# A change to a kernel

A Trainium2 kernel in Tile for eight cores. Each change is traced through the code before it is run; then its result is given, and at the end why.

## The inputs

From the reference program:

~~~python
D_MODEL = 1024
BATCH = 1
SEQ = 512
DEPTH = 2
HEAD_DIM = 64
N_HEADS = D_MODEL // HEAD_DIM
N_MIXERS = 2
N_RWKV = (DEPTH + 1) // 2
N_FOX = DEPTH // 2
RWKV_DECAY_LORA = 64
RWKV_AAA_LORA = 64
RWKV_GATE_LORA = 128
GN_EPS = 64e-5
Q_BLOCK = 128
N_EXPERTS = 16
N_GROUPS = 4
EXPERTS_PER_GROUP = N_EXPERTS // N_GROUPS
TOP_K = 2
D_EXPERT = 512
EXPERT_BLOCK = 128
LN_EPS = 1e-5
ALPHA = (2 * DEPTH) ** 0.25
BETA = (8 * DEPTH) ** -0.25
kernel_name = "hybrid_rwkv7_fox_sharedrouter_moe_deepnorm"
_drawn_inputs = setup_float32
def setup_float32(seed: int = 0) -> dict:
    key = jax.random.key(0)
    ks = jax.random.split(key, 32)
    D, H, N, L_A, L_B = D_MODEL, N_HEADS, HEAD_DIM, N_RWKV, N_FOX
    nrm = lambda i, shape, sc: jax.random.normal(ks[i], shape, jnp.float32) * sc
    unif = lambda i, shape: jax.random.uniform(ks[i], shape, jnp.float32)
    inv = D ** -0.5
    v_cols = jnp.concatenate([jnp.ones((2 * D,)), jnp.full((D,), BETA), jnp.ones((H,))]).astype(jnp.float32)
    return {
        "x": nrm(0, (BATCH, SEQ, D), 1.0),
        "rw_mix": unif(1, (L_A, 6, D)),
        "rw_wr": nrm(2, (L_A, D, D), inv),
        "rw_wk": nrm(3, (L_A, D, D), inv),
        "rw_wv": nrm(4, (L_A, D, D), inv * BETA),
        "rw_wo": nrm(5, (L_A, D, D), inv * BETA),
        "rw_w0": -6.0 + 5.0 * unif(6, (L_A, D)),
        "rw_w1": nrm(7, (L_A, D, RWKV_DECAY_LORA), inv),
        "rw_w2": nrm(8, (L_A, RWKV_DECAY_LORA, D), 0.1 * RWKV_DECAY_LORA ** -0.5),
        "rw_a0": nrm(9, (L_A, D), 0.1),
        "rw_a1": nrm(10, (L_A, D, RWKV_AAA_LORA), inv),
        "rw_a2": nrm(11, (L_A, RWKV_AAA_LORA, D), 0.1 * RWKV_AAA_LORA ** -0.5),
        "rw_g1": nrm(12, (L_A, D, RWKV_GATE_LORA), inv),
        "rw_g2": nrm(13, (L_A, RWKV_GATE_LORA, D), RWKV_GATE_LORA ** -0.5),
        "rw_kk": 0.85 + nrm(14, (L_A, D), 0.05),
        "rw_ka": 1.0 + nrm(15, (L_A, D), 0.05),
        "rw_rk": nrm(16, (L_A, H, N), 0.1),
        "rw_gn_g": 1.0 + nrm(17, (L_A, D), 0.02),
        "rw_gn_b": nrm(18, (L_A, D), 0.02),
        "fx_w_in": nrm(19, (L_B, D, 3 * D + H), inv) * v_cols,
        "fx_b_f": 3.0 + nrm(20, (L_B, H), 0.5),
        "fx_wo": nrm(21, (L_B, D, D), inv * BETA),
        "router_w": nrm(22, (D, N_EXPERTS), inv),
        "router_bias": nrm(23, (N_EXPERTS,), 0.01),
        "moe_w_gate": nrm(24, (DEPTH, N_EXPERTS, D, D_EXPERT), inv * BETA),
        "moe_w_up": nrm(25, (DEPTH, N_EXPERTS, D, D_EXPERT), inv * BETA),
        "moe_w_down": nrm(26, (DEPTH, N_EXPERTS, D_EXPERT, D), D_EXPERT ** -0.5 * BETA),
        "ln_g": 1.0 + nrm(27, (DEPTH, 2, D), 0.02),
        "ln_b": nrm(28, (DEPTH, 2, D), 0.02),
    }
def setup_float32(seed=0):
    import zlib
    import numpy as np
    out = dict(_drawn_inputs(seed))
    spreads = {}
    factors = {'rw_w1': 8.0,
     'rw_w2': 8.0,
     'rw_a0': 5.776,
     'rw_a1': 6.151,
     'rw_a2': 6.462,
     'rw_kk': 5.909,
     'rw_ka': 5.362,
     'rw_rk': 2.668,
     'rw_gn_g': 71.776,
     'rw_gn_b': 69.248,
     'fx_b_f': 32.328,
     'router_bias': 16.482}
    for name, (base, spread) in spreads.items():
        noise = np.random.default_rng([zlib.crc32(name.encode()), seed]).standard_normal(out[name].shape)
        drawn = base * np.exp(spread * noise) if base else spread * noise
        out[name] = __import__('jax').numpy.asarray(drawn.astype(out[name].dtype))
    for name, factor in factors.items():
        out[name] = (out[name] * factor).astype(out[name].dtype)
    return out
def setup_inputs():
    return {k: jnp.asarray(v).astype(jnp.bfloat16) for k, v in setup_float32(0).items()}
~~~

## The kernel

This version passes the check below. Parts that the changes do not touch are left out, as marked.

~~~python
import math
from contextlib import ExitStack
import numpy as np
import ml_dtypes
from concourse import mybir
import concourse.bass as bass
from concourse.kernels.custom_comms.mesh import tile_mesh_allgather_device, tile_mesh_alltoall_device
DBG = {}
DBGON = False
BF = mybir.dt.bfloat16
F32 = mybir.dt.float32
ALU = mybir.AluOpType
# ... lines 13 to 20 left out
def input_shard_spec():
    return {
        "x": (None, ALL8, None),
        "rw_wr": (None, None, ALL8),
        "rw_wk": (None, None, ALL8),
        "rw_wv": (None, None, ALL8),
        "rw_w0": (None, ALL8),
        "rw_w2": (None, None, ALL8),
        "rw_a0": (None, ALL8),
        "rw_a2": (None, None, ALL8),
        "rw_g2": (None, None, ALL8),
        "rw_kk": (None, ALL8),
        "rw_ka": (None, ALL8),
# ... lines 34 to 36 left out
    }
def _consts():
    i = np.arange(128)
    cols = {}
    parts = []
    pos = 0
    def add(name, a):
        nonlocal pos
        cols[name] = (pos, pos + a.shape[1])
        pos += a.shape[1]
        parts.append(a.astype(np.float32))
    up_strict = (i[:, None] < i[None, :]) * 1.0
    up_incl = (i[:, None] <= i[None, :]) * 1.0
    low1 = ((i[:, None] // 2 == i[None, :] // 2) & (i[:, None] > i[None, :])) * 1.0
    add("nups", -up_strict)
    add("xlow", -low1)
    add("xup", low1.T + np.eye(128))
    add("upi", up_incl)
    add("mask2", np.concatenate([up_strict, up_incl], 1))
    for b in (2, 4, 8, 16, 32, 64):
        ev = np.array([j for j in range(128) if (j // b) % 2 == 0])
        add("lv%d" % b, ((i[:, None] // b == ev[None, :] // b + 1) | (i[:, None] == ev[None, :])) * 1.0)
    add("hsel", np.stack([(i < 64) * 1.0, (i >= 64) * 1.0], 1))
    blk = i[:, None] // 64 == i[None, :] // 64
    add("cent", np.eye(128) - blk / 64.0)
    add("tri64", (blk & up_incl.astype(bool)) * 1.0)
    add("ntri64", (blk & up_incl.astype(bool)) * -1.0)
    add("ones64", blk * 1.0)
    add("c65", (i[:, None] % 64 == 0) * np.full((1, 8), 65.0))
    add("iota", np.broadcast_to(np.arange(1, 65)[None, :], (128, 64)))
    add("iotar", np.broadcast_to(65 - np.arange(1, 65)[None, :], (128, 64)))
    add("nbig", np.eye(128) * -30000.0)
    add("ones", np.ones((128, 128)))
    ea = np.float32(ml_dtypes.bfloat16(ALPHA))
    add("ea", np.eye(128) * ea)
    add("eb", np.eye(128) * (ALPHA - ea))
    add("negT", np.where(i[:, None] <= i[None, :], 0.0, -30000.0))
    add("neg", np.where(i[:, None] >= i[None, :], 0.0, -30000.0))
    return np.concatenate(parts, 1).astype(ml_dtypes.bfloat16), cols
def _eye():
    return np.concatenate([np.eye(128), np.stack([np.arange(128) < 64, np.arange(128) >= 64], 1) * 1.0, np.tile(np.arange(8)[None, :] > 0, (128, 1)) * 1.0], 1).astype(ml_dtypes.bfloat16)
def _consts32():
    i = np.arange(128)
    pair = ((i[:, None] % 64) == (i[None, :] % 64)) * 0.5
    return np.concatenate([pair, pair * np.where(i[:, None] < 64, 1.0, -1.0)], 1).astype(np.float32)
def kernel(tc, ins, outs):
    nc = tc.nc
    V, S, P, T, SP = nc.vector, nc.scalar, nc.gpsimd, nc.tensor, nc.sync
    out = outs[0]
    mm = T.matmul
    with tc.sbuf_pool(name="w", bufs=1) as wp, ExitStack() as es:
        def sb(shape, dt, name):
            return wp.tile(shape, dt, name=name)
        rp_cm = tc.sbuf_pool(name="r", bufs=1)
        rp = rp_cm.__enter__()
        pp_cm = tc.psum_pool(name="pr", bufs=4)
        pools = [pp_cm.__enter__()]
        def sr(shape, dt, name):
            return rp.tile(shape, dt, name=name)
        def ps(shape, dt=F32, name="ps", tag="ps"):
            return pools[-1].tile(shape, dt, name=name, tag=tag, bufs=2 if tag == "fl" else None)
        def dbg(name, tile_, shape, dt):
            if not DBGON:
                return
            d = nc.dram_tensor("dbg_" + name, list(shape), dt)
            SP.dma_start(out=d[tuple(slice(None) for _ in shape)], in_=tile_[:])
            DBG["dbg_" + name] = 1
        es.enter_context(tc.manual_schedule(engines={mybir.EngineType.SP}))
        cnp, cc = _consts()
        cdram = nc.inline_tensor(cnp, name="cbf")
        c32dram = nc.inline_tensor(_consts32(), name="cf32")
        e0dram = nc.inline_tensor(_eye(), name="ceye")
        C = sb([128, cnp.shape[1]], BF, "C")
        C32 = sb([128, 256], F32, "C32")
        E0 = sb([128, 138], BF, "E0")
        def c_(name):
            a, b = cc[name]
            return C[:, a:b]
        eye = E0[:, 0:128]
        hsel = E0[:, 128:130]
# ... lines 117 to 127 stand in the diff
        SP.dma_start(out=mix[:], in_=ins["rw_mix"][0].rearrange("j (p k) -> p j k", p=128))
        w1 = sr([128, 8, 64], BF, "w1")
        a1 = sr([128, 8, 64], BF, "a1")
        g1 = sr([128, 8, 128], BF, "g1")
        SP.dma_start(out=w1[:], in_=ins["rw_w1"][0].rearrange("(p k) n -> p k n", p=128))
        SP.dma_start(out=a1[:], in_=ins["rw_a1"][0].rearrange("(p k) n -> p k n", p=128))
        wk = sr([128, 8, 128], BF, "wk")
        wr = sr([128, 8, 128], BF, "wr")
        wv = sr([128, 8, 128], BF, "wv")
# ... lines 137 to 142 stand in the diff
        ET_ = mybir.EngineType
        ms_cm = tc.manual_schedule()
        ms_cm.__enter__()
        nhalf = sb([128, 8], F32, "nhalf")
        P.memset(nhalf[:], -0.5)
        epsc = sb([128, 1], F32, "epsc")
        P.memset(epsc[:], LN_EPS)
        zero = sr([128, 128], BF, "zero")
        P.memset(zero[:], 0.0)
        gneps = sr([128, 1], F32, "gneps")
        P.memset(gneps[:], GN_EPS)
        rst = sr([128, 4, 129], F32, "rst")
        P.memset(rst[:], 1.0)
        P.memset(rst[:, :, 0:1], 0.0)
        sg = sr([128, 4, 129], F32, "sg")
        P.memset(sg[:, :, 0:1], 0.0)
        regs = {}
        for v in (1, -1, 64, 8):
            regs[v] = T.alloc_register("pe_c%d" % (v + 1))
            T.reg_mov(regs[v], v)
        wregs = [T.alloc_register("pe_w%d" % i) for i in range(8)]
        pid_v = V.partition_id()
        flag = sr([128, 1], F32, "flag")
        V.tensor_copy(out=flag[:], in_=E0[:, bass.ds(pid_v + 130, 1)])
        eyeh = sr([128, 64], BF, "eyeh")
        V.tensor_copy(out=eyeh[0:64, :], in_=eye[0:64, 0:64])
        V.tensor_copy(out=eyeh[64:128, :], in_=eye[64:128, 64:128])
        def n4(t):
            return t.rearrange("p (n t) -> p n t", n=4)
        def b4(ap):
            return ap.unsqueeze(1).broadcast_to([128, 4, 128])
        def warm(n):
            pw = ps([128, 512], F32, "warm", "fl")
            for _ in range(n):
                mm(pw[:], lhsT=eye, rhs=zl[2, 0][:].rearrange("p n t -> p (n t)"), start=True, stop=True)
        def mixed(wt, j, n, name, eng):
# ... lines 179 to 185 stand in the diff
                zl[b, h] = sr([128, 4, 128], BF, "zl%d%d" % (b, h))
        def zl_fill(bs):
            for b in bs:
                for h in range(2):
                    P.tensor_copy(out=zl[b, h][:], in_=b4(eye))
        zl_fill((2, 4))
        pt = ps([128, 8, 64], BF, "pt")
        xl = sr([128, 8], BF, "xl")
# ... lines 194 to 201 stand in the diff
            how.tensor_tensor(out=w_b[:], in0=wt[:], in1=mix[:, j, :].unsqueeze(2).broadcast_to([128, 8, 128]), op=ALU.mult)
            return w_b
        def scaled_a(wt, w_b, name, eng):
            w_a = sr([128, 8, 128], BF, name + "a")
            eng.tensor_tensor(out=w_a[:], in0=wt[:], in1=w_b[:], op=ALU.subtract)
            return w_a, w_b
        x_cm = tc.collective(replica_groups=G8, shared_outs=[xa[:], lo_a[:], xla[:]], sems=4)
        xc = x_cm.__enter__()
        xc.remote_dma_broadcast_einops(xla[:].rearrange("p (r k) -> p r k", r=8), xl[:], remote_sem=xc.sems[3], repeat="R p f -> S p R f")
        for a in range(2):
# ... lines 212 to 219 stand in the diff
        V.scalar_tensor_tensor(out=xx[:, :, 0], in0=xla[:, bass.ds(((pid_v + 7) & 7) * 8, 8)], scalar=flag[:], in1=xown[:, :, 0], op0=ALU.mult, op1=ALU.subtract)
        a1b = mixed(a1, 4, 64, "a1b", P)
        zl_fill((8,))
        pl = ps([128, 64], F32, "pl")
        lora = ((pl[0:64, :], w1, w1b), (pl[64:128, :], a1, a1b))
        for o, w_, wb_ in lora:
# ... lines 226 to 231 stand in the diff
        lo_m = sr([128, 64], BF, "lo_m")
        S.activation(out=lo_m[0:64, :], in_=pl[0:64, :], func=ACT.Tanh)
        S.copy(out=lo_m[64:128, :], in_=pl[64:128, :])
        xc.remote_dma_broadcast_einops(lo_a[:], lo_m[:], remote_sem=xc.sems[1], repeat="R p f -> S p R f")
        wkb = scaled_b(wk, 2, "swk", V)
# ... lines 237 to 242 stand in the diff
        xc.wait_inc(xc.sems[1], 16, acquire=[lo_a[:]])
        x_cm.__exit__(None, None, None)
        tick1 = sr([128, 8], BF, "tick1")
        SP.dma_start(out=tick1[:], in_=lo_a[:, 7, 0:8])
        SP.dma_start(out=C[:], in_=cdram[:, :])
        SP.dma_start(out=pk[:, 4:5], in_=ins["rw_rk"].rearrange("o h n -> (h n) o"))
        g2 = sr([128, 128], BF, "g2")
        SP.dma_start(out=g2[:], in_=ins["rw_g2"][0])
        for j, n in ((5, "rw_gn_g"), (6, "rw_gn_b")):
            SP.dma_start(out=pk[:, j : j + 1], in_=ins[n].rearrange("o c -> c o"))
        wo = sb([128, 8, 1024], BF, "wo")
        SP.dma_start(out=wo[:], in_=ins["rw_wo"][0].rearrange("(k p) n -> p k n", p=128))
        wg, wu, wd = [], [], []
        for l in range(1):
            for e in range(2):
                a = sb([128, 8, 512], BF, "wg%d%d" % (l, e))
                b = sb([128, 8, 512], BF, "wu%d%d" % (l, e))
                c = sb([128, 4, 1024], BF, "wd%d%d" % (l, e))
                wg.append(a), wu.append(b), wd.append(c)
        pid_sp = SP.partition_id()
        def load_moe(l, es=(0, 1), parts="gud", gs=range(4)):
            for e in es:
                i = 2 * l + e
                for p_, t, n in (("g", wg, "moe_w_gate"), ("u", wu, "moe_w_up"), ("d", wd, "moe_w_down")):
                    if p_ not in parts:
                        continue
                    src = ins[n][l, bass.ds(pid_sp + 8 * e, 1)].rearrange("o (k p) n -> p (o k) n", p=128)
                    if t is wd:
                        for g in gs:
                            c0 = 512 * (g % 2) + 256 * (g // 2)
                            src = ins[n][l, bass.ds(pid_sp + 8 * e, 1), :, c0 : c0 + 256].rearrange("o (k p) n -> p (o k) n", p=128)
                            SP.dma_start(out=t[i][:, :, 256 * g : 256 * g + 256], in_=src)
                        continue
                    SP.dma_start(out=t[i][:], in_=src)
        load_moe(0, (0,))
        xres = sb([128, 512], BF, "xres")
        for h in range(2):
            SP.dma_start(out=xres[64 * h : 64 * h + 64, :], in_=ins["x"][0, :, 512 * h : 512 * h + 512])
        SP.dma_start(out=C32[:], in_=c32dram[:, :])
        gT = sb([128, 2, 2, 8], BF, "gT")
        for j, n in enumerate(("ln_g", "ln_b")):
            for l in range(2):
                SP.dma_start(out=gT[:, j, l, :].rearrange("p (h q) -> p h q", h=4), in_=ins[n][l, 0].rearrange("(h p q) -> p h q", h=4, q=2))
        rw = sb([128, 8, 16], BF, "rw")
        SP.dma_start(out=rw[:].rearrange("p (h q) n -> p h (q n)", h=4), in_=ins["router_w"].rearrange("(h p q) n -> p h (q n)", h=4, q=2))
        lnp = sb([128, 2, 4, 512], BF, "lnp")
        for j, n in enumerate(("ln_g", "ln_b")):
            for h in range(2):
                src = ins[n].rearrange("(o i) j f -> o (i j) f", o=1)[:, :, 512 * h : 512 * h + 512]
                SP.dma_start(out=lnp[64 * h : 64 * h + 64, j, :, :], in_=src.broadcast_to([64, 4, 512]))
        rb = sb([128, 16], BF, "rb")
        SP.dma_start(out=rb[:], in_=ins["router_bias"].rearrange("(o n) -> o n", o=1).broadcast_to([128, 16]))
        load_moe(0, (1,), "gu")
        wk_ = scaled_a(wk, wkb, "swk", V)
        wvb = scaled_b(wv, 3, "swv", P)
        wv_ = scaled_a(wv, wvb, "swv", P)
        zl_fill((16, 32, 64))
        pf = sr([128, 12], F32, "pf")
        V.tensor_scalar(out=pf[:, 0:2], in0=pk[:, 0:2], scalar1=0.5, scalar2=None, op0=ALU.mult)
        V.tensor_copy(out=pf[:, 2:3], in_=pk[:, 2:3])
        V.tensor_scalar(out=pf[:, 3:4], in0=pk[:, 3:4], scalar1=0.5, scalar2=None, op0=ALU.mult)
        V.tensor_scalar(out=pf[:, 4:5], in0=pk[:, 3:4], scalar1=-0.5, scalar2=1.0, op0=ALU.mult, op1=ALU.add)
        wr_ = scaled_a(wr, scaled_b(wr, 0, "swr", V), "swr", V)
        def proj(wts, name):
            p_ = ps([128, 512], F32, name, "fl")
            todo = []
            def one(k):
                mm(p_[:], lhsT=wts[0][:, k, :], rhs=xa[:, k // 4, :, k % 4, :], start=k == 0, stop=False, skip_group_check=True)
            def two(k):
                mm(p_[:, 1:449].rearrange("p (r t) -> p r t", t=64), lhsT=wts[1][:, k, :], rhs=xa[:, k // 4, 0:7, k % 4, :], start=False, stop=False, skip_group_check=True)
                mm(p_[:, 449:512], lhsT=wts[1][:, k, :], rhs=xa[:, k // 4, 7, k % 4, 0:63], start=False, stop=k == 7, skip_group_check=True)
            todo = [(one, k) for k in range(8)] + [(two, k) for k in range(8)]
            def go(n):
                for _ in range(min(n, len(todo))):
                    f, k = todo.pop(0)
                    f(k)
            return p_, go
        kps, kgo = proj(wk_, "kps")
        kgo(8)
        wps = ps([128, 8, 64], F32, "wps")
        mm(wps[:], lhsT=wa2[0:64, :], rhs=lo_a[0:64, :, :], start=True, stop=True)
# ... lines 324 to 327 left out
        S.activation(out=thw[:], in_=wps[:].rearrange("p r t -> p (r t)"), func=ACT.Tanh, bias=pf[:, 0:1], scale=0.5)
        tha = sr([128, 512], BF, "tha")
        S.activation(out=tha[:], in_=aps[:].rearrange("p r t -> p (r t)"), func=ACT.Tanh, bias=pf[:, 1:2], scale=0.5)
        V.tensor_scalar(out=sg[:, :, 1:129], in0=thw[:].rearrange("p (n t) -> p n t", n=4), scalar1=0.5, scalar2=0.5, op0=ALU.mult, op1=ALU.add)
        cum = sr([128, 4, 129], F32, "cum")
        V.tensor_tensor_scan(out=cum[:].rearrange("p n t -> p (n t)"), data0=rst[:].rearrange("p n t -> p (n t)"), data1=sg[:].rearrange("p n t -> p (n t)"), initial=0.0, op0=ALU.mult, op1=ALU.add)
        cm = sr([128, 4, 129], F32, "cm")
        V.tensor_tensor(out=cm[:], in0=cum[:], in1=cum[:, :, 64:65].broadcast_to([128, 4, 129]), op=ALU.subtract)
        kkr = sr([128, 4, 128], BF, "kkr")
        S.activation(out=kkr[:], in_=n4(kps[:]), func=ACT.Copy, scale=pf[:, 2:3])
        Pe = sr([128, 4, 129], BF, "Pe")
        S.activation(out=Pe[:], in_=cm[:], func=ACT.Exp, scale=-KAPPA)
        Pi = sr([128, 4, 128], BF, "Pi")
        S.activation(out=Pi[:], in_=cm[:, :, 1:129], func=ACT.Exp, scale=KAPPA)
# ... lines 342 to 344 left out
        S.activation(out=pm[:], in_=cum[:, :, 64], func=ACT.Exp, scale=-KAPPA)
        S.activation(out=pl_[:], in_=cm[:, :, 128], func=ACT.Exp, scale=-KAPPA)
        kkf = kkr[:].rearrange("p n t -> p (n t)")
        sq = sr([128, 512], BF, "sq")
        V.tensor_tensor(out=sq[:], in0=kkf, in1=kkf, op=ALU.mult)
        aa = sr([128, 512], BF, "aa")
        V.tensor_scalar(out=aa[:], in0=tha[:], scalar1=0.5, scalar2=0.5, op0=ALU.mult, op1=ALU.add)
        V.tensor_tensor(out=aa[:], in0=aa[:], in1=kkf, op=ALU.mult)
        pl2 = ps([128, 64], F32, "pl2")
        for j, (w_, r_) in enumerate(((g1, xown), (g1b, xx))):
            for k in range(8):
                mm(pl2[:], lhsT=w_[:, k, :], rhs=r_[:, k, :], start=j + k == 0, stop=j * k == 7, skip_group_check=True)
        lo_t = sr([128, 64], F32, "lo_t")
        S.activation(out=lo_t[:], in_=pl2[:], func=ACT.Tanh, scale=0.5)
# ... lines 359 to 361 left out
        def tpose(src, tag="ps", ns=range(4)):
            pt = ps([128, 4, 128], BF, "pt", tag)
            for n in ns:
                T.transpose(out=pt[:, n, :], in_=src[:, n, :], identity=eye)
            return pt
# ... lines 367 to 371 left out
        V.tensor_scalar(out=r2[:], in0=ssp[:], scalar1=1e-24, scalar2=None, op0=ALU.max)
        V.reciprocal(out=r2[:], in_=r2[:])
        kkn = sr([128, 4, 2, 64], BF, "kkn")
        V.tensor_tensor(out=kkn[:], in0=pkt[:].rearrange("p n (h j) -> p n h j", h=2), in1=r2[:].unsqueeze(3).broadcast_to([128, 4, 2, 64]), op=ALU.mult)
# ... lines 376 to 380 left out
        V.tensor_tensor(out=bT[:], in0=n4(aa[:]), in1=Pi[:], op=ALU.mult)
        pkn = ps([128, 4, 128], BF, "pt")
        for n in range(4):
            T.transpose(out=pkn[:, n, :], in_=kkn[:, n].rearrange("p h j -> p (h j)"), identity=eye)
        V.tensor_scalar(out=lo_s[:], in0=lo_t[:], scalar1=0.5, scalar2=0.5, op0=ALU.mult, op1=ALU.add)
        gc.remote_dma_broadcast_einops(lo_g[:], lo_s[:], remote_sem=gc.sems[0], repeat="R p f -> S p R f")
        KR = sr([128, 4, 2, 128], BF, "KR")
        V.tensor_tensor(out=KR[:, :, 0, :], in0=pkn[:], in1=Pe[:, :, 0:128], op=ALU.mult)
        rgo(3)
        t1 = sr([128, 512], BF, "t1")
        V.tensor_scalar(out=t1[:], in0=tha[:], scalar1=pf[:, 3:4], scalar2=pf[:, 4:5], op0=ALU.mult, op1=ALU.add)
# ... lines 392 to 400 left out
        S.copy(out=rsb[:], in_=rps[:])
        for h in range(2):
# ... lines 403 to 408 left out
            if h == 0:
# ... lines 410 to 412 left out
                P.tensor_tensor(out=kT[:], in0=n4(kmod[:]), in1=Pi[:], op=ALU.mult)
        rkm = sr([128, 512], BF, "rkm")
        P.tensor_tensor(out=rkm[:], in0=rsb[:], in1=kmod[:], op=ALU.mult)
        V.tensor_tensor(out=KR[:, :, 1, :], in0=n4(rsb[:]), in1=Pe[:, :, 1:129], op=ALU.mult)
# ... lines 417 to 442 left out
        P.tensor_copy(out=pf[:, 5:7], in_=pk[:, 5:7])
        P.tensor_scalar(out=blk[:], in0=c_("ones64"), scalar1=pk[:, 4:5], scalar2=None, op0=ALU.mult)
        P.tensor_tensor(out=dsc[:], in0=pl_[:, 0:3], in1=pm[:, 1:4], op=ALU.mult)
# ... lines 446 to 458 left out
        def gram_b_ev(h, half, dve=False):
# ... lines 460 to 466 left out
            (V if dve else P).tensor_tensor(out=o, in0=raw[:], in1=m_, op=ALU.mult)
# ... lines 468 to 473 left out
        def gram_q_ev(h):
            raw = sr([128, 4, 128], BF, "rawq%d" % h)
            S.copy(out=raw[:], in_=held["q", h][:])
            P.tensor_tensor(out=QT[h][:], in0=raw[:], in1=b4(c_("upi")), op=ALU.mult)
# ... lines 478 to 510 left out
        def bonus_gate():
            S.activation(out=bonT[:], in_=bonT[:], func=ACT.Identity, bias=pf[:, 6:7])
            P.tensor_tensor(out=AT_[:], in0=bonT[:], in1=gT_[:], op=ALU.mult)
# ... lines 514 to 524 left out
        def router_w():
            P.tensor_tensor(out=gw[:].rearrange("p a b k n -> p (a b) k n"), in0=rw[:].unsqueeze(1).broadcast_to([128, 4, 8, 16]), in1=gT[:].rearrange("p a b k -> p (a b) k").unsqueeze(3).broadcast_to([128, 4, 8, 16]), op=ALU.mult)
# ... lines 527 to 559 left out
                py = ps([128, 4, 64], F32, "py")
# ... lines 561 to 584 left out
        S.mul(out=GT[:], in_=held["gate"][:].rearrange("p r t -> p (r t)"), mul=pf[:, 5:6])
# ... lines 586 to 601 left out
        V.tensor_scalar(out=ST[:, 0, :], in0=pcs[:, 0, :], scalar1=dsc[:, 0:1], scalar2=None, op0=ALU.mult)
        AT = sr([128, 2, 64], BF, "AT")
        V.tensor_tensor(out=AT[:], in0=pa[:], in1=eyeh[:].unsqueeze(1).broadcast_to([128, 2, 64]), op=ALU.add)
        V.tensor_tensor(out=Cs[:, 1:3], in0=pcs[:, 1:3], in1=dsc[:, 1:3].unsqueeze(2).broadcast_to([128, 2, 64]), op=ALU.mult)
# ... lines 606 to 629 left out
        def y_out(p):
            y = yp[:, :, 2 * p : 2 * p + 2, :].rearrange("p h n i -> p n h i")
            V.tensor_tensor(out=yt[p][:], in0=y, in1=ss[p][:].unsqueeze(3).broadcast_to([128, 2, 2, 64]), op=ALU.mult)
            held["y", p] = ps([128, 256], BF, "pt")
# ... lines 634 to 646 left out
        warm(1)
        y_last(1)
        state(2)
        warm(1)
# ... lines 651 to 654 left out
        S.activation(out=ss[0][:], in_=ss[0][:], func=ACT.Ln, scale=1.0 / 64, bias=gneps[:])
        y_stats(1)
        S.activation(out=ss[0][:], in_=ss[0][:], func=ACT.Exp, scale=-0.5)
# ... lines 658 to 663 left out
        S.copy(out=cw[:], in_=pw[:])
        warm(3)
# ... lines 666 to 669 left out
        warm(5)
# ... lines 671 to 674 left out
        SP.dma_start(out=tick2[:], in_=yrecv[:, 7, 0:8])
# ... lines 676 to 683 left out
        for pc in range(2):
            zp = ps([128, 256], F32, "zp")
            for j, n in enumerate(("ea", "eb")):
# ... lines 687 to 707 left out
        V.tensor_scalar(out=rb5[:], in0=rb[:], scalar1=0.5, scalar2=None, op0=ALU.add)
# ... lines 709 to 713 left out
        def warm2(n):
            pw = ps([128, 512], F32, "warm")
# ... lines 716 to 723 left out
        def wo_stage(recv, w_, res):
            ln_start()
            zps = [residual_mm(res, pc) for pc in range(2)]
            for pc in range(2):
                zp = zps[pc]
                for k in range(8):
                    for h in range(2):
                        c0 = 512 * h + 256 * pc
                        mm(zp[64 * h : 64 * h + 64, :], lhsT=recv[:, k, :], rhs=w_[:, k, c0 : c0 + 256], start=False, stop=k == 7, skip_group_check=True)
            return zps
        def to_T(src, dst, pc, strided=False):
            pt = ps([128, 2, 128], BF, "pt")
            for jj in range(2):
                j = 2 * pc + jj
                T.transpose(out=pt[:, jj, :], in_=src[:, 256 * pc + jj : 256 * pc + 256 : 2] if strided else src[:, 128 * j : 128 * j + 128], identity=eye)
            S.copy(out=dst[:].rearrange("p (h j) t -> p j h t", h=2)[:, 2 * pc : 2 * pc + 2] if strided else dst[:, pc].rearrange("p (h j) t -> p j h t", h=2), in_=pt[:].rearrange("p j (h t) -> p j h t", h=2))
# ... lines 740 to 742 left out
        def layer_norm(zps, ln, send=None, route=False):
# ... lines 744 to 764 left out
            if route:
                P.tensor_tensor(out=vr[:, 0:1], in0=vr[:, 0:1], in1=nhalf[:, 0:1], op=ALU.pow)
# ... lines 767 to 780 left out
            for pc, cs in enumerate(halves):
# ... lines 782 to 786 left out
            for pc, cs in enumerate(halves):
# ... lines 788 to 843 left out
        def moe(l, ln, zps, after):
# ... lines 845 to 875 left out
            P.tensor_scalar(out=wb[:, 0:2], in0=wi[:], scalar1=32.5, scalar2=None, op0=ALU.is_lt)
            P.tensor_scalar(out=wb[:, 3:5], in0=wi[:], scalar1=16.5, scalar2=None, op0=ALU.is_lt)
            P.tensor_tensor(out=wb[:, 2:3], in0=wb[:, 0:1], in1=wb[:, 1:2], op=ALU.mult)
            P.tensor_scalar(out=wint[:, 2:7], in0=wb[:], scalar1=-511.0, scalar2=512.0, op0=ALU.mult, op1=ALU.add)
            P.tensor_scalar(out=wint[:, 7:8], in0=wb[:, 0:1], scalar1=-255.0, scalar2=256.0, op0=ALU.mult, op1=ALU.add)
# ... lines 881 to 900 left out
            for e, name in enumerate(("iota", "iotar")):
# ... lines 902 to 904 left out
            for e in range(2):
                i = 2 * l + e
                def hid_mm(j, g, k):
                    p_, w_ = banks[j % 2][g], (wu if g else wg)[i]
                    lhsT = w_[:, k, 128 * j : 128 * j + 128]
# ... lines 910 to 946 left out
            with tc.collective(replica_groups=G8, shared_outs=[big[0][:]], sems=4) as cc_:
                def down(po, q, e, c0, n):
                    ep = q // 2
                    for j in range(4):
# ... lines 951 to 956 left out
                        if sr_ is not None:
# ... lines 958 to 964 left out
                pt = ps([128, 4, 64], BF, "pt")
                for q in range(4):
                    T.transpose(out=pt[:, q, :], in_=own[:, q].rearrange("p c t -> p (c t)"), identity=eye[0:64, 0:64])
                S.copy(out=PB[:], in_=pt[:])
                for pc in range(2):
                    for q in range(4):
# ... lines 971 to 985 left out
                        for i, (pp, qa, qb) in enumerate(pieces):
                            if (pp, qb) == (pc, q + 1):
                                cc_.remote_dma_broadcast_einops(precv[pc][:, qa:qb].rearrange("p q f -> p (q f)"), psend[pc][:, qa:qb].rearrange("p q f -> p (q f)"), remote_sem=cc_.sems[i], rearrange="R (S t) f -> S (R t) f")
                for i, (pp, qa, qb) in enumerate(pieces):
# ... lines 990 to 1001 left out
        def prefetch(ga):
            tick = sl_([64, 16], BF, "tick")
            SP.dma_start(out=tick[:], in_=ga[0:64, 7, 0:16])
            for j in range(3):
                SP.dma_start(out=wqk[:, :, 128 * j : 128 * j + 128], in_=ins["fx_w_in"][0, :, bass.ds(pid_sp * 128 + 1024 * j, 128)].rearrange("(k p) n -> p k n", p=128))
            SP.dma_start(out=wff[:], in_=ins["fx_w_in"][0, :, 3072:3088].rearrange("(k p) n -> p k n", p=128))
            SP.dma_start(out=bfb[:], in_=ins["fx_b_f"][0:1, :].broadcast_to([128, 16]))
# ... lines 1009 to 1011 left out
        SP.dma_start(out=tick4[:], in_=big[0][:, 7, 0:8])
# ... lines 1013 to 1022 left out
        P.memset(c3[:], 0.0)
        P.memset(c3[:, :, 32::64], -1.0)
        P.memset(mxp[:], 0.0)
        P.memset(va[:, :, :, 64:65], 1.0)
        for h in range(2):
            b = 64 - 64 * h
            P.memset(qh[h][b : b + 32, :], 1.0)
            P.memset(qh[h][b + 32 : b + 64, :], 0.0)
# ... lines 1031 to 1037 left out
        P.memset(rst2[:], 1.0)
        cl = sl_([128, 4, 2], F32, "cl")
        nl3 = sl_([128, 3, 16], BF, "nl3")
        P.memset(tot[:], 0.0)
# ... lines 1042 to 1053 left out
        V.tensor_tensor(out=uf[:], in0=pf_[:], in1=bfb[:], op=ALU.add)
        V.scalar_tensor_tensor(out=ua[:], in0=uf[:], scalar=-1.0, in1=uf[:], op0=ALU.mult, op1=ALU.max)
        S.activation(out=ua[:], in_=ua[:], func=ACT.Exp, scale=-1.0)
        S.activation(out=ua[:], in_=ua[:], func=ACT.Ln, bias=1.0)
        V.scalar_tensor_tensor(out=nl[:], in0=uf[:], scalar=0.0, in1=ua[:], op0=ALU.min, op1=ALU.subtract, reverse1=True)
        V.tensor_copy(out=nl3[:, 0], in_=nl[:])
        V.tensor_tensor(out=nl[:], in0=nl[:], in1=nl3[:, 0], op=ALU.subtract)
        V.tensor_copy(out=nl3[:, 1], in_=nl[:])
        V.tensor_tensor(out=nl3[:, 2], in0=nl[:], in1=nl3[:, 1], op=ALU.subtract)
        warm2(4)
        f_.wait_inc(f_.sems[0], 16, acquire=[hTa[:, 0]])
        pk = ps([128, 8, 64], F32, "p_")
# ... lines 1066 to 1070 left out
        qkv_mm(pk, 1, KA)
# ... lines 1072 to 1075 left out
        V.tensor_copy(out=ncs[:].rearrange("p s j h -> p j s h"), in_=pcs[:].rearrange("p j (s h) -> p j s h", h=2))
# ... lines 1077 to 1082 left out
        qkv_mm(pk, 1, KB)
# ... lines 1084 to 1086 left out
        SP.dma_start(out=tick3[:], in_=nlr[:, 7, 0, :])
        load_moe(1, (0,), "d", (3,))
        SP.dma_start(out=fwo[:], in_=ins["fx_wo"][0].rearrange("(k p) n -> p k n", p=128))
# ... lines 1090 to 1094 left out
        V.tensor_copy(out=c3[:, :, 0::64], in_=clr)
        V.tensor_tensor(out=cr[:], in0=clr, in1=c3[:, :, 0::64], op=ALU.subtract)
        V.tensor_copy(out=c3[:, :, 1::64], in_=cr[:])
        V.tensor_tensor(out=c3[:, :, 2::64], in0=cr[:], in1=c3[:, :, 1::64], op=ALU.subtract)
# ... lines 1099 to 1103 left out
        S.copy(out=kh[0][0:64, :], in_=fl(pk[0:64]))
        S.copy(out=kh[1][64:128, :], in_=fl(pk[64:128]))
        V.tensor_copy(out=kh[0][64:128, :], in_=fl(pct[64:128]))
        V.tensor_copy(out=kh[1][0:64, :], in_=fl(pct[0:64]))
# ... lines 1108 to 1159 left out
        def o_T(i):
            pt = ps([128, 2, 128], BF, "pt")
            for a in range(2):
                T.transpose(out=pt[:, a, :], in_=pos[i][:, a].rearrange("p h v -> p (h v)"), identity=eye)
            S.copy(out=osend[:, 2 * i - 2 : 2 * i + 2, :], in_=pt[:].rearrange("p a (s t) -> p (a s) t", s=2))
# ... lines 1165 to 1187 left out
        V.tensor_copy(out=vT[:], in_=fl(pv[:]))
# ... lines 1189 to 1206 left out
        V.tensor_copy(out=va[:, :, :, 0:64], in_=pvt[:].rearrange("p n (h v) -> p n h v", h=2))
# ... lines 1208 to 1225 left out
        SP.dma_start(out=tick5[:], in_=orecv[:, 7, 0:8])
# ... lines 1227 to 1232 left out
        with tc.collective(replica_groups=G8, shared_outs=[oall], sems=2) as cc_:
            layer_norm(zps, 3, lambda pc, h4b: cc_.remote_dma_broadcast_einops(oall[:, pc], h4b[:, 256 * pc : 256 * pc + 256], remote_sem=cc_.sems[pc], repeat="R p f -> S p R f"))
            fin.__exit__(None, None, None)
            for pc in range(2):
                cc_.wait_inc(cc_.sems[pc], 16, acquire=[oall[:, pc]])
                for h in range(2):
                    c0 = 512 * h + 256 * pc
                    dst = out[0].rearrange("(r t) f -> t r f", r=8)[:, :, c0 : c0 + 256]
                    (SP if h else S).dma_start(out=dst, in_=oall[64 * h : 64 * h + 64, pc])
~~~

## The check

Each version is built for the chip and then run in the instruction-level simulator with its race detector on. The run must end, and the outputs must be finite and agree with the reference within bounds. A version can fail by a data race, a semaphore race, a deadlock, NaN or inf, wrong values, a read of memory that it has not written, or a refusal by the build. The simulator fills memory that was never written with NaN and refuses most reads of bytes that still belong to an earlier tile. Tile gives a tile its slot at its first write; tiles of one tag take their slots in the order in which the code first writes them, while other ready work may be reordered; a deadlock over slots is found when the kernel is built.

## Change 1, to the kernel above

~~~diff
--- before.py
+++ after.py
@@ -117,11 +117,11 @@
         xo_n = sr([64, 1024], BF, "xo_n")
         S.dma_start(out=xo_n[:], in_=ins["x"][0])
         pk = sr([128, 8], BF, "pk")
-        for j, n in enumerate(("rw_w0", "rw_a0", "rw_kk", "rw_ka")):
-            S.dma_start(out=pk[:, j : j + 1], in_=ins[n].rearrange("o c -> c o"))
         wa2 = sr([128, 128], BF, "wa2")
         S.dma_start(out=wa2[0:64, :], in_=ins["rw_w2"][0])
         S.dma_start(out=wa2[64:128, :], in_=ins["rw_a2"][0])
+        for j, n in enumerate(("rw_w0", "rw_a0")):
+            (SP if j > 1 else S).dma_start(out=pk[:, j : j + 1], in_=ins[n].rearrange("o c -> c o"))
         tc.keep_in_program_order(S.preload_act_table_set("exp_and_others"))
         SP.dma_start(out=E0[:], in_=e0dram[:, :])
         mix = sr([128, 6, 8], BF, "mix")
@@ -137,6 +137,8 @@
         def wload(t, n):
             SP.dma_start(out=t[:], in_=ins[n][0].rearrange("(p k) n -> p k n", p=128))
         wload(wk, "rw_wk")
+        for j, n in ((2, "rw_kk"), (3, "rw_ka")):
+            SP.dma_start(out=pk[:, j : j + 1], in_=ins[n].rearrange("o c -> c o"))
         lo_a = sr([128, 8, 64], BF, "lo_a")
         lo_g = sr([128, 8, 64], BF, "lo_g")
         xown = sr([128, 8, 64], BF, "xown")
@@ -179,7 +181,6 @@
             w_b = sr([128, 8, n], BF, name)
             eng.tensor_tensor(out=w_b[:], in0=wt[:], in1=mix[:, j, :].unsqueeze(2).broadcast_to([128, 8, n]), op=ALU.mult)
             return w_b
-        w1b = mixed(w1, 1, 64, "w1b", V)
         zl = {}
         for b in (2, 4, 8, 16, 32, 64):
             for h in range(2):
@@ -194,8 +195,8 @@
         xla = sr([128, 64], BF, "xla")
         for k in range(8):
             T.transpose(out=pt[:, k, :], in_=xo_n[:, k::8], identity=eye[0:64, 0:64])
+        V.tensor_copy(out=xown[:], in_=pt[:])
         V.tensor_copy(out=xl[:], in_=pt[:, :, 63])
-        V.tensor_copy(out=xown[:], in_=pt[:])
         xa = sr([128, 2, 8, 4, 64], BF, "xa")
         def scaled_b(wt, j, name, how):
             w_b = sr([128, 8, 128], BF, name + "b")
@@ -212,8 +213,7 @@
             xc.remote_dma_broadcast_einops(xa[:, a].rearrange("p r k t -> p r (k t)"), xown[:, 4 * a : 4 * a + 4].rearrange("p k t -> p (k t)"), remote_sem=xc.sems[2 * a], repeat="R p f -> S p R f")
         tick0 = sr([128, 8], BF, "tick0")
         SP.dma_start(out=tick0[:], in_=xown[:, 7, 0:8])
-        wload(wr, "rw_wr")
-        SP.dma_start(out=g1[:], in_=ins["rw_g1"][0].rearrange("(p k) n -> p k n", p=128))
+        w1b = mixed(w1, 1, 64, "w1b", V)
         xx = sr([128, 8, 64], BF, "xx")
         V.tensor_tensor(out=xx[:, :, 1:64], in0=xown[:, :, 0:63], in1=xown[:, :, 1:64], op=ALU.subtract)
         xc.wait_inc(xc.sems[3], 16, acquire=[xla[:]])
@@ -226,6 +226,8 @@
             for k in range(8):
                 mm(o, lhsT=w_[:, k, :], rhs=xown[:, k, :], start=k == 0, stop=False, skip_group_check=True)
         for o, w_, wb_ in lora:
+            if w_ is a1:
+                warm(2)
             for k in range(8):
                 mm(o, lhsT=wb_[:, k, :], rhs=xx[:, k, :], start=False, stop=k == 7, skip_group_check=True)
         warm(3)
@@ -237,6 +239,8 @@
         g1b = mixed(g1, 5, 128, "g1b", P)
         tickv = sr([128, 8], BF, "tickv")
         SP.dma_start(out=tickv[:], in_=lo_m[:, 0:8])
+        wload(wr, "rw_wr")
+        SP.dma_start(out=g1[:], in_=ins["rw_g1"][0].rearrange("(p k) n -> p k n", p=128))
         wload(wv, "rw_wv")
         for a in range(2):
             xc.wait_inc(xc.sems[2 * a], 16, acquire=[xa[:, a]])
~~~

### Trace

1. The hunks, in order.
   - (a) S queue: the four `pk` column loads become two (`rw_w0`, `rw_a0` into columns 0 and 1), placed after the two `wa2` loads.
   - (b) SP queue: columns 2 and 3 of `pk` (`rw_kk`, `rw_ka`) load after `wload(wk, "rw_wk")`.
   - (c) `w1b = mixed(w1, 1, 64, "w1b", V)` leaves its early place.
   - (d) The copies of `pt` to `xown` and to `xl` swap places on V.
   - (e) `wload(wr, "rw_wr")` and the DMA into `g1` leave the place after `tick0`; `w1b` is now made there.
   - (f) `warm(2)` is added in the second `lora` loop before the `a1` matmuls: PSUM tag "fl", tile [128, 512] F32.
   - (g) The loads of `wr` and `g1` return after the `tickv` DMA.

2. Hunk (a). The tuple has two names, so j is 0 then 1; `(SP if j > 1 else S)` gives S both times. Columns 0 and 1 are written as [128, 1] bf16. Their first printed reader is `V.tensor_scalar(out=pf[:, 0:2], in0=pk[:, 0:2], ...)`, far below, and a tile dependency covers it.

3. Hunk (b). `for j, n in ((2, "rw_kk"), (3, "rw_ka"))` writes columns 2 and 3. Their readers, `pf[:, 2:3]`, `pf[:, 3:4]` and `pf[:, 4:5]`, come later in the code. All four columns are still written once each, and columns 4 to 6 are loaded by the old SP lines. The DMAs on two queues touch disjoint columns, so their unordered completion does no harm.

4. Hunks (c) and (e), for `w1b`. Does anyone read `w1b` before its new place? The name first appears in `lora = ((pl[0:64, :], w1, w1b), ...)`, below the new line. Its inputs `w1` and `mix` are loaded by SP above. On V it now stands between the `pt` copies and the `xx` subtraction, with no wait depending on it in a circle: `w1` comes from DRAM.

5. Hunk (d). `xown` and `xl` both read the finished `pt`: `xown` takes [128, 8, 64], `xl` takes column 63 of each of the eight blocks. Neither reads the other. The broadcasts of `xl` and `xown` come after both copies, so the swap changes only timing.

6. Hunk (f). Does `warm(2)` disturb the open groups in `pl`? `warm` takes its own tile under "fl", while `pl` is under "ps". The PSUM page of the Trainium skill says `first_mm` clears bits only in the output's own bank; PSUM tiles are padded to a bank each, so `pl` keeps its bits. The operand `zl[2, 0]` was filled by `zl_fill((2, 4))` above. Slots: `warm(2)` takes one of two "fl" slots, `warm(3)` the second, `kps` waits for the first, whose only accessors are two earlier matmuls on T. No cycle arises.

7. Hunk (g), for `wr`. Its first readers are in `scaled_b(wr, 0, "swr", V)` and `scaled_a(wr, ...)`, both well below the new load. That move is sound.

8. Hunk (g), for `g1`. Who reads it first? The context of the hunk, in order, is `g1b = mixed(g1, 5, 128, "g1b", P)`, then `tickv = sr(...)`, `SP.dma_start(out=tickv[:], in_=lo_m[:, 0:8])`, `wload(wr, "rw_wr")`, `SP.dma_start(out=g1[:], in_=ins["rw_g1"][0]...)`. So the Pool multiply precedes the only load. `mixed` runs `eng.tensor_tensor(out=w_b[:], in0=wt[:], ...)` with `wt` = `g1`, all [128, 8, 128] of it.

9. Could another line fill `g1` earlier? `g1 = sr([128, 8, 128], BF, "g1")` is a bare allocation; the two loads beside it are for `w1` and `a1`. From there to `g1b` every line is either printed or in the diff, and the only write of `g1` was the removed line of hunk (e). None remains before the read.

10. Could Tile order the read after the load? Dependencies follow the order in which instructions are traced: the read comes first, so the later DMA becomes a write after a read and waits for Pool. The multiply therefore never sees `rw_g1`. At that read `g1` has had no first write, so no slot holds its data: the bytes are unwritten. Carried on, NaN would enter `g1b` and then `pl2` through `mm(pl2[:], lhsT=w_[:, k, :], ...)`, but the read itself comes earlier.

11. Remaining place: the SP order. `wr` and `g1` now queue behind `tickv`, which needs `lo_m`; `lo_m` needs `w1`, `a1`, `mix`, `xown` and `xla`, none of which needs `wr` or `g1`. No hang follows.

12. Weighing: one fault, certain on every schedule: `g1b` is computed from `g1` before anything writes it. The forecast is a refused read of unwritten memory; NaN in the outputs is the second possibility, if the read is let through.

Verdict before the run: it reads memory that it has not written, or goes out of bounds (chance of passing: 3 in 100).

### Result

The version read memory that it had not written, or went out of bounds.

~~~text
concourse.bass_interp.WorkerFailure: Worker process crashed during simulation: 1 (exit code 1), 2 (exit code 1), 3 (exit code 1), 4 (exit code 1), 6 (exit code 1), 7 (exit code 1)
Worker 1 raised RuntimeError: Attempt to read data for sbuf tensor g1_122 (id: 15) accessed memory that's uninitialized
(The other workers' errors are in this exception's `raised`, and on stderr.)
~~~

## Trying a fix

Step 8 already found it: the unwritten tensor `g1_122` in worker 1's error is the tile `g1`, read by `g1b = mixed(g1, 5, 128, "g1b", P)` before hunk (g)'s load. A repair must put that multiply after the load; moving only the multiply keeps the deferred load.

~~~diff
--- before.py
+++ after.py
@@ -237,9 +237,9 @@
         xc.remote_dma_broadcast_einops(lo_a[:], lo_m[:], remote_sem=xc.sems[1], repeat="R p f -> S p R f")
         wkb = scaled_b(wk, 2, "swk", V)
-        g1b = mixed(g1, 5, 128, "g1b", P)
         tickv = sr([128, 8], BF, "tickv")
         SP.dma_start(out=tickv[:], in_=lo_m[:, 0:8])
         wload(wr, "rw_wr")
         SP.dma_start(out=g1[:], in_=ins["rw_g1"][0].rearrange("(p k) n -> p k n", p=128))
+        g1b = mixed(g1, 5, 128, "g1b", P)
         wload(wv, "rw_wv")
         for a in range(2):
~~~

The Pool multiply now follows the only write of `g1`, so it gains a wait for that DMA; the `pl2` matmuls, its readers, stand far below. The load waits behind `tickv` for `lo_m`, which needs nothing from `g1b`, so no cycle closes. No tile, size or count changes. The remaining risk is a second fault of the change in left-out lines that the early stop hid; that risk looks small. Chance of passing: 90 in 100.

The patched version passed the check.

The run confirms that the `g1b` multiply had to follow the load of `g1`; the patched version was not run on a chip. The patch cures the fault and keeps every hunk. It gives up the early multiply: Pool work that stands below it, such as `wvb`, comes after a multiply that waits for the DMA into `g1`. In the kernel before the change that multiply waited for such a DMA too, but the DMA was issued after `tick0`; it now stands behind `tickv`. Loading `g1` above the old `g1b` line would also mend it, but would take back part of hunk (g). No hunk was tested alone.

## Why change 1 failed

The deciding rule is the code's own order: Tile draws dependencies from the order in which accesses are traced, so a read waits only for writes that stand above it. In the kernel before the change, the DMA after `tick0` stood above the `g1b` line and gave the multiply its wait.

A chip would be harmed too, by the code's data flow: `g1b` would be formed from whatever bytes lay there, and `pl2` takes it against `xx`. No chip run is shown.

The trace in hindsight. The forecast was right. Step 8 decided it; steps 9 and 10 closed the two ways out, an earlier write and a reordering by Tile. The "fl" slots of step 6 and the SP order of step 11 are kept in the patched version, which passes, so neither hid a second fault that the check could see. Step 9's claim that no other line fills `g1` rests on the lines from its allocation to `g1b`, all of which are printed or in the diff.

To carry over. When a load is moved later in a Tile kernel, find every reader of its tile and check that the first one, including a Pool pre-scaling of weights, still stands below the load in the code.
